# A change to a kernel

A Trainium2 kernel in raw Bass. Each change is traced through the code before it is run; then its result is given, and at the end why.

## The inputs

From the reference program:

~~~python
D_MODEL = 2048
BATCH = 1
SEQ = 256
DEPTH = 1
GDN_HEAD_DIM = 128
GDN_HEADS = D_MODEL // GDN_HEAD_DIM
GDN_WIDTH = GDN_HEADS * GDN_HEAD_DIM
CONV_K = 4
CHUNK = 64
SWA_HEAD_DIM = 64
SWA_Q_HEADS = D_MODEL // SWA_HEAD_DIM
SWA_KV_HEADS = SWA_Q_HEADS // 8
SWA_Q_WIDTH = SWA_Q_HEADS * SWA_HEAD_DIM
SWA_KV_WIDTH = SWA_KV_HEADS * SWA_HEAD_DIM
WINDOW = 128
N_BRANCH = 2
D_FF = 4 * D_MODEL
PROJ_SIZES = (3 * GDN_WIDTH, GDN_WIDTH, GDN_HEADS, GDN_HEADS, SWA_Q_WIDTH, SWA_KV_WIDTH, SWA_KV_WIDTH, N_BRANCH * D_MODEL)
D_IN = 3 * GDN_WIDTH + GDN_WIDTH + 2 * GDN_HEADS + SWA_Q_WIDTH + 2 * SWA_KV_WIDTH + N_BRANCH * D_MODEL
NORM_EPS = 1e-6
kernel_name = "hybrid_gdn_swa_gated_parallel_trunk"
_drawn_inputs = setup_inputs
def setup_inputs(seed: int = 0) -> dict:
    key = jax.random.key(seed)
    ks = jax.random.split(key, 16)
    f32 = jnp.float32
    nrm = lambda k, shape, scale: jax.random.normal(k, shape, f32) * scale
    dt = jnp.exp(jax.random.uniform(ks[5], (DEPTH, GDN_HEADS), f32, np.log(1e-3), np.log(1e-1)))
    return {
        "x": jax.random.normal(ks[0], (BATCH, SEQ, D_MODEL), f32),
        "norm1_g": 1.0 + nrm(ks[1], (DEPTH, D_MODEL), 0.02),
        "w_in": nrm(ks[2], (DEPTH, D_MODEL, D_IN), D_MODEL ** -0.5),
        "conv_w": nrm(ks[3], (DEPTH, CONV_K, 3 * GDN_WIDTH), CONV_K ** -0.5),
        "a_log": jnp.log(jax.random.uniform(ks[4], (DEPTH, GDN_HEADS), f32, 1.0, 16.0)),
        "dt_bias": dt + jnp.log(-jnp.expm1(-dt)),
        "gdn_norm_g": 1.0 + nrm(ks[6], (DEPTH, GDN_HEAD_DIM), 0.02),
        "attn_sinks": nrm(ks[7], (DEPTH, SWA_Q_HEADS), 0.5),
        "w_branch_gdn": nrm(ks[8], (DEPTH, GDN_WIDTH, D_MODEL), GDN_WIDTH ** -0.5),
        "w_branch_swa": nrm(ks[9], (DEPTH, SWA_Q_WIDTH, D_MODEL), SWA_Q_WIDTH ** -0.5),
        "w_out": nrm(ks[10], (DEPTH, D_MODEL, D_MODEL), D_MODEL ** -0.5),
        "norm2_g": 1.0 + nrm(ks[11], (DEPTH, D_MODEL), 0.02),
        "w_ff_up": nrm(ks[12], (DEPTH, D_MODEL, D_FF), D_MODEL ** -0.5),
        "w_ff_down": nrm(ks[13], (DEPTH, D_FF, D_MODEL), D_FF ** -0.5),
        "final_norm_g": 1.0 + nrm(ks[14], (D_MODEL,), 0.02),
    }
def setup_inputs(seed=0):
    import zlib
    import numpy as np
    out = dict(_drawn_inputs(seed))
    spreads = {}
    factors = {'norm1_g': 4.347,
     'gdn_norm_g': 8.0,
     'attn_sinks': 142.203,
     'norm2_g': 12.745,
     'final_norm_g': 21.416}
    for name, (base, spread) in spreads.items():
        noise = np.random.default_rng([zlib.crc32(name.encode()), seed]).standard_normal(out[name].shape)
        drawn = base * np.exp(spread * noise) if base else spread * noise
        out[name] = jnp.asarray(drawn.astype(out[name].dtype))
    for name, factor in factors.items():
        out[name] = (out[name] * factor).astype(out[name].dtype)
    return out
~~~

## The kernel

This version passes the check below. Parts that the changes do not touch are left out, as marked.

~~~python
from contextlib import ExitStack
import concourse.bass as bass
from concourse import mybir
import numpy as np
ALU = mybir.AluOpType
ACT = mybir.ActivationFunctionType
F32 = mybir.dt.float32
F32R = mybir.dt.float32r
AX_X = mybir.AxisListType.X
P = 128
T = 256
NT = T // P
D = 2048
KT = D // P
DFF = 4 * D
NB = 512
HG = 4
NG = 4
C = 64
NCH = T // C
U = NT * HG
HQ = 8
CK = 2
CPO = KT // CK
# ... lines 25 to 27 left out
NEG = -3.0e38
# ... lines 29 to 34 left out
FF_UP, FF_DOWN = 8, 4
CH_FF = OUT_FF * CPO
CH_HALF = FF_UP * CPO + FF_DOWN * 2 * CPO
# ... lines 38 to 55 left out
DVE_CW, DVE_PAR = -23, 0
DVE_TAPS = {ITEM_K: (-5, 0, 4), ITEM_Q: (8, 8, 11), ITEM_V: (30, 31, 31)}
DVE_SILU = {ITEM_K: 5, ITEM_Q: 16, ITEM_V: 33}
DVE_ROWS, DVE_NK, DVE_KK, DVE_EYE, DVE_KQM, DVE_NQ, DVE_VB, DVE_Z = 4, 7, 14, 17, 18, 23, 35, 41
DVE_INV = (20, 21, 29, 31, 34)
# ... lines 61 to 69 stand in the diff
            return where.enter_context(nc.sbuf_tensor(name, shape, dt))
        def sem(name):
            return ctx.enter_context(nc.semaphore(name))
        masks = sb("masks_sb", [P, 4 * P + 12 * C])
        colp = sb("colp_sb", [P, 48 * 4 + 2 * KT + 3])
# ... lines 75 to 83 left out
        xres = sb("xres", [P, NT, D])
        kT = sb("kT", [P, 4, T])
        vs = sb("vs", [P, NT, 4 * C])
        with ExitStack() as first:
            wba = sb("wba", [P, 2 * NB], F32R, first)
        with ExitStack() as mixers:
            og_hi = sb("og_hi", [P, KT, T], F32R, mixers)
            og_lo = sb("og_lo", [P, KT, T], F32R, mixers)
            with ExitStack() as gdn:
# ... lines 93 to 100 left out
                solve = sb("solve", [P, U, 2, C], where=gdn)
                S = sb("S", [P, HG, P], where=gdn)
                scall = sb("scall", [P, 9 * 32], where=gdn)
                scg = sb("scg", [P, 9 * U], where=gdn)
                cwg = sb("cwg", [P, 3, HG, 4], where=gdn)
                rg = sb("rg", [P, 5, 8], where=gdn)
            with ExitStack() as swa:
                os_hi = sb("os_hi", [P, KT, T], F32R, swa)
                os_lo = sb("os_lo", [P, KT, T], F32R, swa)
# ... lines 110 to 118 stand in the diff
                esink = sb("esink", [P, HQ, 2], where=swa)
        with ExitStack() as mlp:
            act_hi = sb("act_hi", [P, 32, T], F32R, mlp)
            act_lo = sb("act_lo", [P, 32, T], F32R, mlp)
            rbuf = sb("rbuf", [P, 2, NT, NB], where=mlp)
            nat = sb("nat", [P, NT, D], where=mlp)
            fgain = sb("fgain_sb", [P, D], where=mlp)
        acc = ctx.enter_context(nc.psum_tensor("acc", [P, 2, NT, NB], F32))
        J = ctx.enter_context(nc.psum_tensor("J", [P, 4, NB], F32))
        ident, tri, chunk_ones, ones = (masks[:, i * P:(i + 1) * P] for i in range(4))
# ... lines 129 to 135 left out
        slopes, sinks = rowp[:, 64:96], rowp[:, 96:128]
# ... lines 137 to 170 left out
        def s_new(hd):
            m, par = divmod(hd, 2)
            return J[:, 1, (2 + m) * P:(3 + m) * P] if par else J[:, 2, m * P:(m + 1) * P]
        def og_head(og, g, hd):
            return og[:, bass.ds(g * HG + hd, 1), :].rearrange("p a (c k) -> p (a c) k", c=NCH)
        uq = zs2[:, 0:U * C].rearrange("p (u c) -> p u c", u=U)
        osq = [mat(i).rearrange("p (h a) c -> p h (a c)", h=HG) for i in (M_KQ, M_AT)]
        def scu(kind):
# ... lines 179 to 184 stand in the diff
        ident_in, colp_in = sem("ident_in"), sem("colp_in")
        params_in, x_in, x_back, raw_in = sem("params_in"), [sem(f"x_in{i}") for i in range(5)], [sem(f"x_back{i}") for i in range(4)], [sem(f"raw_in{i}") for i in range(RING)]
        hi_ready, lo_ready, chunk_used = sem("hi_ready"), sem("lo_ready"), sem("chunk_used")
        ssq_x, sum_link, sum_ready, half_ready, r_x = (
            sem(n) for n in ("ssq_x", "sum_link", "sum_ready", "half_ready", "r_x"))
# ... lines 190 to 209 left out
        kv_a, kv_d, kv_T, kT_done, sq_a, sq_d = (sem(n) for n in ("kv_a", "kv_d", "kv_T", "kT_done", "sq_a", "sq_d"))
        dist_in, q_T, qT_a, qT_d = (sem(n) for n in ("dist_in", "q_T", "qT_a", "qT_d"))
        score_done, bias_done, pick_link, max_link, negm_done, exps_done = (
            sem(n) for n in ("score_done", "bias_done", "pick_link", "max_link", "negm_done", "exps_done"))
        p_T, pT_copied, own_cut, prev_cut, pv_done, l_link, prob_done = (sem(n) for n in ("p_T", "pT_copied", "own_cut", "prev_cut", "pv_done", "l_link", "prob_done"))
        os_hi_done, os_lo_done = sem("os_hi_done"), sem("os_lo_done")
        gate_done, merged, merge_link = sem("gate_done"), sem("merged"), sem("merge_link")
# ... lines 217 to 222 left out
        def _(sp):
            for i in range(4):
                sp.dma_start(raw[:, i], weights[i]).then_inc(raw_in[i], 16)
                for n in ((0, 1) if i == 0 else (i + 1,)):
                    cols = X_COLS[n]
                    sp.dma_start(xres[:, :, cols], x[:, :, cols]).then_inc(x_in[n], 16)
# ... lines 229 to 237 left out
            sp.dma_start(dist[:], dist_d).then_inc(dist_in, 16)
# ... lines 239 to 247 left out
        def _(pe):
            mm, tr = nc.tensor.matmul, nc.tensor.transpose
# ... lines 250 to 255 left out
            def by_halves(c0, par, aT_hi, aT_lo, nch):
                for t in range(NT):
                    for c in range(nch - RING, nch):
                        if t == 0:
                            pe.wait_ge(lo_ready, c0 + (c + 1))
# ... lines 261 to 263 left out
            def output(c0, par, aT_hi, aT_lo, free, jobs=None, nch=CPO, h0=0, before=None, end=None, fine=None):
                for c in range(nch if end is None else end):
                    if before:
                        before(c)
                    pe.wait_ge(lo_ready, c0 + (c + 1))
                    if c == 0:
                        for s_free, v in free:
                            if not isinstance(v, int) or v > 0:
                                pe.wait_ge(s_free, v)
                    for k in range(CK):
                        for t in range(NT):
                            last = product(par, t, aT_hi, aT_lo, c, k, c == 0 and k == 0, c == nch - 1 and k == CK - 1)
                            if k == CK - 1 and t == NT - 1:
                                last.then_inc(chunk_used, 1)
                            if fine:
                                fine(NT * (h0 + c * CK + k) + t)
                        if jobs:
                            jobs(h0 + c * CK + k)
# ... lines 282 to 292 left out
            def turn_group(src, b0, sem_, dst_cols=None):
                for m in range(HG):
                    for t in range(NT):
                        ins = tr(J[:, b0 + m // 2, (m % 2) * T + t * P:(m % 2) * T + (t + 1) * P],
                                 src[:, t, m * P:(m + 1) * P], ident)
                ins.then_inc(sem_, 1)
# ... lines 299 to 350 left out
            def gdn_step(s, g):
                k_step(s, g)
                if s == PE_ROWS:
                    pe.wait_ge(rows_rhs, 2 * g + 1)
                    pe.wait_ge(og_lo_done, 2 * g + 2)
                    mm(J[:, 2], chunk_ones, mat(M_B0), start=True, stop=True).then_inc(rows_done, 1)
# ... lines 357 to 396 left out
                for c in range(NCH):
# ... lines 398 to 421 left out
                    if s == PE_P3[c]:
# ... lines 423 to 425 left out
                        for m in range(2):
                            for par in range(2):
                                r = rows(par)
                                ins = mm(s_new(2 * m + par), kn3[r, 2 * c + m], VO[r, m * P:(m + 1) * P], start=True, stop=True)
                        ins.then_inc(p3_done, 1)
                if s == PE_OT:
                    pe.wait_ge(on_done, g + 1)
                    for u in range(U):
# ... lines 434 to 480 stand in the diff
                    pe.wait_ge(wba_ready, 2)
                    for kt in range(KT):
                        w = slice(kt * 64, (kt + 1) * 64)
                        o = J[0:64, 1, 0:T]
                        mm(o, wba[:, w], hT_hi[:, kt, :], start=(kt == 0), stop=False)
                        ins = mm(o, wba[:, w], hT_lo[:, kt, :], start=False, stop=(kt == KT - 1))
# ... lines 487 to 513 left out
            def turn_pair(k, j, filled, value):
                def job(h):
                    if h == 6:
                        pe.wait_ge(filled, value)
                        for b in range(2):
                            bank(k, 2 * j + b, xres)
                return job
            def window(w, jobs, fine):
                for n in range(4):
                    free = [] if w == 0 and n < 2 else [(rawg_a, 4 * w + (n - 1)), (rawg_d, 4 * w + (n - 1))]
                    turned = turning_x if w == 0 and n == 0 else None
# ... lines 525 to 552 left out
            pe.wait_ge(sq_a, 3)
            pe.wait_ge(sq_d, 3)
            def mix1(j):
                c0 = j * (2 * CPO) + OUT_MIX1 * CPO
                output(c0, 1, hT_hi, hT_lo, [(gate_done, j)], lambda h: swa_step(h, j), h0=0)
# ... lines 558 to 568 stand in the diff
                       turn_pair(2, i - 1, x_added, i) if i else turn_last(1, merged, 8),
                       before=turned_by(1) if i == 0 else None)
            def up_out(p, c0, prev, free, before=None, first=None):
                def job(h):
                    if first is not None:
# ... lines 574 to 580 left out
            for hf in range(2):
                c0, r0, x0 = CH_FF + hf * CH_HALF, FF_UP * hf, 4 + 4 * hf
# ... lines 583 to 604 left out
        def _(act):
            A = nc.scalar.activation
            def split(q, k):
# ... lines 608 to 613 left out
                A(w_hi[:, slot], raw[:, slot], ACT.Copy).then_inc(hi_ready, 1)
            def output(q0, jobs, epilogue, nch=CPO, h0=0, turned=None):
                for c in range(nch):
                    split(q0, c + AHEAD)
                    if turned is not None and c + 2 < CPO:
                        turn(turned, c + 2)
                    for k in range(CK):
                        if jobs:
                            jobs(h0 + c * CK + k)
                epilogue()
# ... lines 624 to 646 left out
            def turn_pair(k, j, then=None):
                def job(h):
                    if h == 6 or h == 10:
                        turn(k, 2 * j + (h - 6) // 4)
                    if then is not None:
                        then(h)
                return job
# ... lines 654 to 659 left out
            def norm_squares(n, g, dst3, i):
                act.wait_ge(back_T, 3 * g + (n + 1))
                for u in range(U):
                    ins = A(dst3[:, u], J[:, BANK[n] + u // HG, (u % HG) * P:(u % HG + 1) * P], ACT.Square,
                            accum_out=rg[:, i, u:u + 1])
# ... lines 665 to 674 left out
            def gdn_step(h, g):
                k_step(h, g)
                if h == ACT_EXP:
                    act.wait_ge(arg_done, g + 1)
                    A(mat(M_X), mat(M_X), ACT.Exp)
                    A(mat(M_U), mat(M_U), ACT.Exp, scale=-1.0).then_inc(exp_done, 1)
# ... lines 681 to 698 left out
                for lv in range(LEVELS):
                    if h == ACT_INV[lv]:
                        act.wait_ge(vpass, LEVELS * g + (lv + 1))
                        A(mat(M_V).rearrange("p (a b) c -> p b a c", b=2),
                          J[:, 0:2, 0:U * C // 2].rearrange("p b (a c) -> p b a c", c=C), ACT.Copy).then_inc(vcopy, 1)
# ... lines 704 to 716 left out
                for c in range(NCH):
                    if h == ACT_VO[c]:
                        act.wait_ge(p2_done, NCH * g + (c + 1))
                        A(VO[:, 0:2 * P], J[:, 1, 0:2 * P], ACT.Copy).then_inc(vo_done, 1)
                        if c == 0:
                            A(vU[:, 0:2 * P], J[:, 3, 0:2 * P], ACT.Copy).then_inc(o_done, 1)
                        else:
                            A(VO[:, 2 * P:4 * P], J[:, 3, 0:2 * P], ACT.Copy).then_inc(vq_done, 1)
                for t in range(NT):
                    if h == ACT_OSQ[t]:
                        act.wait_ge(qt_done, g + 1)
                        act.wait_ge(o_done, NCH * g + (NCH + 2 * t + 2))
                        for u in range(t * HG, (t + 1) * HG):
                            ins = A(osq[t][:, u % HG], qn3[:, u], ACT.Square, accum_out=rg[:, 2, u:u + 1])
                        ins.then_inc(osq_done, 1)
                if h == ACT_OT:
                    act.wait_ge(o_T, g + 1)
                    for b in range(2):
                        src = J[:, 2 + b].rearrange("p (c a k) -> p a c k", c=NCH, a=2)
# ... lines 736 to 769 stand in the diff
            A(part[:, 0, 0:1], stat[:, 4:5], ACT.Copy)
            act.wait_ge(colp_in, 16)
            for k in range(AHEAD):
                split(0, k)
                if k < 2:
# ... lines 775 to 777 left out
            def decay_step(h):
                if h < 2 * 2 * 4 and h % 2 == 0:
# ... lines 780 to 784 left out
                    A(nat1[:, t, w], xres[:, t, w], ACT.Square, accum_out=part[:, t, i:i + 1]).then_inc(ssq_x, 1)
                if h == 17:
                    act.wait_ge(params_in, 48)
                    A(wba_hi, w_ba_sb, ACT.Copy).then_inc(wba_ready, 1)
                if h == 22:
                    act.wait_ge(ba_link, 1)
                    A(tb.rearrange("p (t h) -> p t h", t=NT), ba3[:, :, 0], ACT.Tanh, scale=0.5)
                    A(ea, a_log, ACT.Exp).then_inc(ba_act, 1)
# ... lines 793 to 795 left out
                    A(e, e, ACT.Exp, scale=-1.0).then_inc(ba_act, 1)
                    act.wait_ge(ba_act, 3)
                    A(l, e, ACT.Ln, bias=1.0).then_inc(ba_act, 1)
                if h == 32:
# ... lines 800 to 804 left out
                    A(sc[:, CHDEC0:CHDEC1 + 1].rearrange("p c t h -> p (c t h)"), J[:, 1, 96:160], ACT.Exp).then_inc(ba_act, 1)
                    act.wait_ge(ba_link, 6)
                    A(fl(K_DEC), fl(K_DEC), ACT.Exp).then_inc(ba_act, 1)
            def read(q_end, ops):
                def f():
                    act.wait_ge(chunk_used, RING * q_end)
                    ops()
                return f
            def window(q0, jobs):
                for n in range(4):
                    def ops(n=n):
# ... lines 816 to 825 left out
                        else:
                            A(rawg[:, n, 0], acc[:, n % 2, 0], ACT.Copy, scale=row_scale(0, 0)).then_inc(rawg_a, 1)
                    output(q0 + n * (CPO // RING), jobs, read(q0 + (n + 1) * (CPO // RING), ops), h0=16 * n,
                           turned=0 if q0 == 0 and n == 0 else None)
# ... lines 830 to 847 left out
            for n in range(5):
                def ops(n=n):
                    if n == 0:
# ... lines 851 to 854 left out
                        A(vs[:, 0], acc[:, 0, 0, T:2 * T], ACT.Copy, scale=row_scale(0, 0)).then_inc(kv_a, 1)
                    else:
                        A(xres[:, 0, (n - 1) * NB:n * NB], acc[:, n % 2, 0], ACT.Copy,
                          scale=row_scale(Q_SCALE, 0)).then_inc(sq_a, 1)
                q = (OUT_SWA + n) * (CPO // RING)
                output(q, kv_step, read(q + CPO // RING, ops), h0=16 * n)
            def gate(par, k):
                def ops():
                    if not isinstance(k, int) or k > 0:
                        act.wait_ge(merged, k)
                    for t in range(NT):
                        ins = A(gb[:, t], acc[:, par, t], ACT.Tanh, scale=row_scale(GATE_SCALE, t))
                    ins.then_inc(gate_done, 1)
                return ops
            act.wait_ge(og_lo_done, 2 * NG + 2)
            def mix1(j):
                q = j * 4 + OUT_MIX1 * 2
                output(q, lambda h: swa_step(h, j), read(q + 2, gate(1, j)), h0=0)
# ... lines 873 to 881 stand in the diff
                    if h == 4 and n:
                        act.wait_ge(x_added, first + n)
                        squares(n - 1, dst)
                return job
            for i in range(4):
                output((OUT_WO + i) * 2, turn_pair(2, i - 1, add_squares(i, 0, nat[:, :, 0:NB])) if i else turn_last(1), lambda: None)
# ... lines 888 to 922 left out
            for t in range(NT):
                act.wait_ge(half_added, t + 1)
                A(rbuf[:, 0, t], xres[:, t, 3 * NB:], ACT.Square, accum_out=part[:, t, 3:4]).then_inc(ssq_x, 1)
# ... lines 926 to 928 left out
                A(nat[:, t, w], nat[:, t, w], ACT.Copy, scale=row_scale(2, t)).then_inc(y_act, 1)
# ... lines 930 to 932 left out
        def _(dve):
            V = nc.vector
            tt, ts, stt = V.tensor_tensor, V.tensor_scalar, V.scalar_tensor_tensor
            def split(q, k):
# ... lines 937 to 940 left out
                tt(w_lo[:, slot], raw[:, slot], w_hi[:, slot].bitcast(F32), ALU.subtract).then_inc(lo_ready, 1)
            def output(q0, jobs, epilogue, nch=CPO, h0=0, turned=None):
                for c in range(nch):
                    split(q0, c + AHEAD)
                    if turned is not None and c + 2 < CPO:
                        turn(turned, c + 2)
                    for k in range(CK):
                        if jobs:
                            jobs(h0 + c * CK + k)
                epilogue()
            def turn(k, i):
                hi, lo = (og_hi, og_lo) if k == 1 else (hT_hi, hT_lo)
# ... lines 953 to 974 left out
            def k_step(h, g):
                if h == DVE_CW:
                    V.tensor_copy(cwg[:], conv_w[:, :, bass.ds(g * HG, HG), :]).then_inc(cw_ready, 1)
# ... lines 978 to 983 left out
            def gdn_step(h, g):
                if h == DVE_PAR:
# ... lines 986 to 988 left out
                    V.tensor_copy(scg[:, 0:7 * U].rearrange("p (k m) -> p k m", m=2),
                                  scall[:, 0:7 * 32].rearrange("p (k m) -> p k m", m=8)[:, :, bass.ds(g * 2, 2)]).then_inc(par_ready, 1)
# ... lines 991 to 997 left out
                if h == DVE_NK:
# ... lines 999 to 1001 left out
                    V.reciprocal(rg[:, 4], rg[:, 0]).then_inc(inv_link, 1)
# ... lines 1003 to 1019 left out
                if h == DVE_EYE:
                    dve.wait_ge(xu_link, g + 1)
                    tt(mat(M_X), mat(M_X), over(eye64, U), ALU.add)
                    tt(uq, uq, over(eye64, U), ALU.add).then_inc(u0_ready, 1)
# ... lines 1024 to 1053 left out
                if h == DVE_Z:
                    dve.wait_ge(tanh_done, 4 * g + 4)
                    stt(out=zs2, in0=zs2, scalar=1.0, in1=z_raw, op0=ALU.add, op1=ALU.mult).then_inc(silu_done, 1)
                for lv in range(LEVELS):
                    if h == DVE_INV[lv]:
# ... lines 1059 to 1061 left out
                        if lv < LEVELS - 1:
                            tt(uq, uq, z, ALU.subtract).then_inc(inv_done, 1)
# ... lines 1064 to 1068 left out
                for c in range(NCH):
# ... lines 1070 to 1085 left out
                    if h == DVE_S[c]:
                        dve.wait_ge(p3_done, 3 * g + (c + 1))
                        if c == 0:
                            V.tensor_copy(S[:, 0::2], J[:, 2, 0:2 * P].rearrange("p (m e) -> p m e", m=2))
                            V.tensor_copy(S[:, 1::2], J[:, 1, 2 * P:4 * P].rearrange("p (m e) -> p m e", m=2)).then_inc(s_ready, 1)
# ... lines 1091 to 1096 left out
                if h == DVE_OSUM:
                    dve.wait_ge(osq_done, 2 * g + 2)
                    dve.wait_ge(nq_done, g + 1)
                    stt(out=rg[:, 2], in0=rg[:, 2], scalar=4.0 / P, in1=rg[:, 3], op0=ALU.mult, op1=ALU.add).then_inc(ossq_done, 1)
                if h == DVE_OSCALE:
                    dve.wait_ge(or_done, g + 1)
                    dve.wait_ge(silu_done, 4 * g + 4)
                    for u in range(U):
                        ins = stt(out=qn3[:, u], in0=qn3[:, u], scalar=rg[:, 2, u:u + 1], in1=zs3[:, u], op0=ALU.mult, op1=ALU.mult)
                    ins.then_inc(on_done, 1)
                if h == DVE_OT:
                    dve.wait_ge(o_T, g + 1)
                    for b in range(2):
                        dve.wait_ge(og_hi_done, 2 * g + (b + 1))
                        src = J[:, 2 + b].rearrange("p (c a k) -> p a c k", c=NCH, a=2)
                        for par in range(2):
                            hi, lo = (og_head(o, g, 2 * b + par) for o in (og_hi, og_lo))
# ... lines 1114 to 1146 stand in the diff
                        dve.wait_ge(l_link, j * HQ + (2 * i + 1))
                        V.reciprocal(lsum[:, pair], lsum[:, pair]).then_inc(l_link, 1)
# ... lines 1149 to 1168 stand in the diff
                dve.wait_ge(sum_link, k + 1)
                ts(stat[:, 0:2], stat[:, 0:2], 1.0 / D, EPS, ALU.mult, ALU.add).then_inc(sum_ready, 1)
            def turn_last(k, then=None):
                def job(h):
                    if h == 4 or h == 6:
# ... lines 1174 to 1177 left out
            def turn_pair(k, j):
                def job(h):
                    if h == 6 or h == 10:
                        turn(k, 2 * j + (h - 6) // 4)
                return job
# ... lines 1183 to 1189 left out
            def decay_step(h):
                if h == 15:
                    row_sums(0)
                if h == 17:
                    dve.wait_ge(wba_ready, 1)
                    tt(wba_lo, w_ba_sb, wba_hi.bitcast(F32), ALU.subtract).then_inc(wba_ready, 1)
                if h == 20:
                    dve.wait_ge(ba_done, 1)
                    V.tensor_copy(baT, J[0:64, 1, 0:T]).then_inc(baT_ready, 1)
                if h == 22:
# ... lines 1200 to 1204 left out
                    tt(a2.rearrange("p (t h) -> p t h", t=NT), ba3[:, :, 1], dt_bias.rearrange("p (t h) -> p t h", t=NT),
                       ALU.add).then_inc(ba_link, 1)
                    dve.wait_ge(ba_link, 2)
                    ts(mx, a2, 0.0, None, ALU.max).then_inc(ba_link, 1)
                    dve.wait_ge(ba_act, 4)
                    dve.wait_ge(ba_link, 3)
                    tt(mx, mx, l, ALU.add).then_inc(ba_link, 1)
                    dve.wait_ge(ba_link, 4)
                    stt(out=flat(G), in0=mx, scalar=-1.0, in1=ea, op0=ALU.mult, op1=ALU.mult).then_inc(g_ready, 1)
                    ts(flat(BETA), tb, 0.5, 0.5, ALU.mult, ALU.add)
                    ts(flat(BHALF), tb, 0.25, 0.25, ALU.mult, ALU.add).then_inc(ba_link, 1)
                    dve.wait_ge(g_ready, 1)
                    for ck in range(2):
                        ts(flat(CHDEC0 + ck), flat(G), chunk_sel[:, ck:ck + 1], None, ALU.mult).then_inc(g_ready, 1)
                if h == 32:
                    dve.wait_ge(ba_act, 5)
                    dve.wait_ge(ba_link, 5)
                    tt(flat(K_DEC), J[:, 1, 32:64], flat(DCOL), ALU.subtract).then_inc(ba_link, 1)
                    V.memset(S[:, 0:2], 0.0).then_inc(og_lo_done, 2)
                    V.memset(S[:, 2:4], 0.0).then_inc(o_done, NCH)
# ... lines 1225 to 1239 left out
            def read(q_end, ops):
                def f():
                    dve.wait_ge(chunk_used, RING * q_end)
                    ops()
                return f
            def window(q0, jobs):
                for n in range(4):
                    def ops(n=n):
# ... lines 1248 to 1257 left out
                        else:
                            ts(rawg[:, n, 1], acc[:, n % 2, 1], row_scale(0, 1), None, ALU.mult).then_inc(rawg_d, 1)
                    output(q0 + n * (CPO // RING), jobs, read(q0 + (n + 1) * (CPO // RING), ops), h0=16 * n,
                           turned=0 if q0 == 0 and n == 0 else None)
# ... lines 1262 to 1272 left out
            for n in range(5):
                def ops(n=n):
                    if n == 0:
# ... lines 1276 to 1279 left out
                        ts(vs[:, 1], acc[:, 0, 1, T:2 * T], row_scale(0, 1), None, ALU.mult).then_inc(kv_d, 1)
                    else:
                        ts(xres[:, 1, (n - 1) * NB:n * NB], acc[:, n % 2, 1], row_scale(Q_SCALE, 1), None,
                           ALU.mult).then_inc(sq_d, 1)
                q = (OUT_SWA + n) * (CPO // RING)
                output(q, lambda h: gdn_step(h, NG - 1), read(q + CPO // RING, ops), h0=16 * n)
            for j in range(4):
                q = j * 4 + OUT_MIX1 * 2
                def merge(j=j):
                    dve.wait_ge(gate_done, j + 1)
                    dve.wait_ge(q_T, j + 1)
                    for t in range(NT):
                        ins = stt(out=xres[:, t, bass.ds(j * NB, NB)], in0=gb[:, t], scalar=1.0, in1=acc[:, 0, t],
                                  op0=ALU.add, op1=ALU.mult)
# ... lines 1294 to 1299 stand in the diff
                    dve.wait_ge(gate_done, j + 5)
                    for t in range(NT):
                        ins = stt(out=gb[:, t], in0=gb[:, t], scalar=1.0, in1=acc[:, 0, t], op0=ALU.add, op1=ALU.mult)
                    ins.then_inc(merge_link, 1)
# ... lines 1304 to 1310 stand in the diff
                    def ops():
                        if back is not None:
                            dve.wait_ge(x_back[back], 16)
                        for t in range(NT):
                            dst = xres[:, t, col]
                            ins = tt(dst, dst, acc[:, par, t], ALU.add)
# ... lines 1317 to 1358 left out
            for t in range(NT):
                dve.wait_ge(half_used, t + 1)
                tt(xres[:, t, w3], xres[:, t, w3], acc[:, 1 - (FF_DOWN - 1) % 2, t], ALU.add).then_inc(half_added, 1)
                dve.wait_ge(half_added, t + 1)
                tt(nat[:, t, w3], xres[:, t, w3], fgain[:, w3], ALU.mult).then_inc(nat_link, 1)
                dve.wait_ge(ssq_x, 16 + t)
                V.tensor_reduce(stat[:, t:t + 1], part[:, t], AX_X, ALU.add).then_inc(sum_link, 1)
                dve.wait_ge(sum_link, 3 + t)
                ts(stat[:, t:t + 1], stat[:, t:t + 1], 1.0 / D, EPS, ALU.mult, ALU.add).then_inc(sum_ready, 1)
# ... lines 1368 to 1370 left out
                for i in (0, 1, 3):
                    w = slice(i * NB, (i + 1) * NB)
                    ts(nat[:, t, w], nat[:, t, w], row_scale(2, t), None, ALU.mult).then_inc(y_dve, 1)
        @block.gpsimd
        def _(pool):
            tt, ts = nc.gpsimd.tensor_tensor, nc.gpsimd.tensor_scalar
# ... lines 1377 to 1387 left out
            for k, f in ((Q_SCALE, 0.125), (GATE_SCALE, 0.5)):
                ts(stat[:, 16 + 2 * k:18 + 2 * k], stat[:, 16:18], f, None, ALU.mult).then_inc(r_x, 1)
            def group(g):
# ... lines 1391 to 1394 left out
                tt(mat(M_B0), wide(scu(G), C), over(tri64, U), ALU.mult).then_inc(rows_rhs, 1)
                pool.wait_ge(exp_done, g + 1)
                tt(mat(M_KQ), mat(M_X), over(upi, U), ALU.mult).then_inc(mask_done, 1)
                tt(mat(M_B1), mat(M_X), over(up, U), ALU.mult).then_inc(mask_done, 1)
                tt(mat(M_V), mat(M_U), over(nlow1, U), ALU.mult).then_inc(mask_done, 1)
                pool.wait_ge(beta_done, g + 1)
                tt(mat(M_B0), wide(scu(BETA), C), over(eye64, U), ALU.mult).then_inc(rows_rhs, 1)
                pool.wait_ge(mask_done, 5 * g + 3)
                tt(mat(M_U), mat(M_B1), over(nup1, U), ALU.mult).then_inc(mask_done, 1)
                tt(mat(M_V), mat(M_V), wide(scu(BETA), C), ALU.mult).then_inc(mask_done, 1)
# ... lines 1405 to 1408 left out
                tt(mat(M_B0), mat(M_AT), over(up_level[0], U), ALU.mult).then_inc(bt_ready, 1)
                for lv in range(1, LEVELS):
                    if lv >= 2:
                        pool.wait_ge(vpass, LEVELS * g + (lv - 1))
                    tt(mat(M_B0 + lv % 2), mat(M_AT), over(up_level[lv], U), ALU.mult).then_inc(bt_ready, 1)
# ... lines 1414 to 1416 left out
            for b in range(4):
                pool.wait_ge(turn_T, CPO + 2 * b + 2)
                cols = slice(b * NB, (b + 1) * NB)
                pool.dma_start(xres[:, :, cols], x[:, :, cols]).then_inc(x_back[b], 16)
# ... lines 1421 to 1446 left out
def distances():
    q, k = np.arange(P)[:, None], np.arange(P)[None, :]
    own = np.where(q >= k, k - q, NEG)
    prev = np.where(k > q, k - q - P, NEG)
    return np.concatenate([own, prev, own, q <= k], axis=1).astype(np.float32)
def kernel(**inputs):
# ... lines 1453 to 1485 left out
    slopes = (2.0 ** (-8.0 * _np.arange(1, 33) / 32)).astype(_np.float32)
# ... lines 1487 to 1505 left out
~~~

## The check

Each version is built for the chip and then run in the instruction-level simulator with its race detector on. The run must end, and the outputs must be finite and agree with the reference within bounds. A version can fail by a data race, a semaphore race, a deadlock, NaN or inf, wrong values, a read of memory that it has not written, or a refusal by the build. The simulator fills memory that was never written with NaN and refuses most reads of bytes that still belong to an earlier tile. The race detector takes semaphore waits and drains, with what follows from them, as order. Queue order serves between TensorE's matmuls and transposes, except in the row-tile case below; on another engine it does not order a compute instruction's write after an earlier compute instruction's read, whatever the distance. It also counts as data races, when nothing orders them, two engines on one PSUM bank and 32-partition quadrant, reads included; two matmuls from different row tiles of one tiling mode into one bank and quadrant; and two Pool instructions in which different Q7 cores both read or both write the same 16 partitions, the cores being counted from each operand's start partition. A wait on an engine's compute instruction covers its earlier compute instructions. Most reads of SBUF or PSUM bytes last written under another tensor's name are refused, padding included.

## Change 1, to the kernel above

~~~diff
--- before.py
+++ after.py
@@ -61,9 +61,10 @@
 DVE_RH, DVE_O, DVE_S = (None, 44, 51, 53), (None, 44, 52, 55), (38, 44, 52, None)
 DVE_OSUM, DVE_OSCALE, DVE_OT = 56, 56, 63
 STEPS, HALVES = 64, 128
-PAIRS = HQ // 2
-SCORE, EXPS, PNORM = (4, 11, 17, 23), (6, 13, 19, 25), (9, 15, 21, 26)
-PTURN, PV = (11, 17, 23, 29), (17, 23, 29, 31)
+PAIRS, QUADS = HQ // 2, HQ // 4
+SWA_MIXED, SWA_TURN = (2, 18), (13, 29)
+BIAS, EXPS, PNORM = (2, 5, 18, 21), (4, 7, 20, 23), (8, 11, 24, 27)
+OS_HI, OS_LO = (8, 24), (9, 25)
 def hybrid_trunk(nc, x, weights, w_ba, colp_d, rowp_d, masks_d, dist_d, fgain_d, out):
     with ExitStack() as ctx:
         def sb(name, shape, dt=F32, where=ctx):
@@ -110,9 +111,9 @@
                 gb = sb("gb", [P, NT, NB], where=swa)
                 qTs = sb("qTs", [P, 4, T], where=swa)
                 dist = sb("dist_sb", [P, 4 * P], where=swa)
-                sbuf_s = sb("sbuf_s", [P, 2, 3 * P], where=swa)
-                prob = sb("prob", [P, 2, 2 * P], where=swa)
-                probT = sb("probT", [P, 2, 3 * P], where=swa)
+                sbuf_s = sb("sbuf_s", [P, 4, 3 * P], where=swa)
+                prob = sb("prob", [P, 4, 2 * P], where=swa)
+                probT = sb("probT", [P, 4, 3 * P], where=swa)
                 rmax = sb("rmax", [P, HQ, 2], where=swa)
                 negm = sb("negm", [P, HQ, 2], where=swa)
                 lsum = sb("lsum", [P, HQ, 2], where=swa)
@@ -179,6 +180,8 @@
             return scg[:, kind * U:(kind + 1) * U]
         def wide(a, n):
             return a.unsqueeze(2).broadcast_to([a.shape[0], a.shape[1], n])
+        def spare(t):
+            return J[:, t::2, 2 * P:4 * P]
         def over(a, n):
             return a.unsqueeze(1).broadcast_to([a.shape[0], n, a.shape[1]])
         X_COLS = (slice(0, NB // 2), slice(NB // 2, NB), *(slice(i * NB, (i + 1) * NB) for i in range(1, 4)))
@@ -434,47 +437,57 @@
                         c, m = divmod(u, 2)
                         ins = tr(J[:, 2 + m, c * P:(c + 1) * P], qn3[:, u], ident)
                     ins.then_inc(o_T, 1)
+            def turn_q(j):
+                pe.wait_ge(sq_a, j + 1)
+                pe.wait_ge(sq_d, j + 1)
+                for m in range(HG):
+                    for t in range(NT):
+                        ins = tr(J[:, 2 * (m % 2) + m // 2, (2 + t) * P:(3 + t) * P],
+                                 xres[:, t, j * NB + m * P:j * NB + (m + 1) * P], ident)
+                ins.then_inc(q_T, 1)
+            def values(n):
+                j = n // QUADS
+                pe.wait_ge(pT_copied, n + 1)
+                pe.wait_ge(prev_cut, n + 1)
+                for a in range(2):
+                    for t in range(NT):
+                        for s in range(t + 1):
+                            for pb in range(2):
+                                ins = mm(J[pb * C:(pb + 1) * C, 2 * a + t, 3 * P:4 * P], vs[:, s, j * C:(j + 1) * C],
+                                         probT[:, 2 * a + pb, (t + s) * P:(t + s + 1) * P], start=(s == 0), stop=(s == t))
+                ins.then_inc(pv_done, 1)
+            def scores(n):
+                j, q = divmod(n, QUADS)
+                pe.wait_ge(qT_a, j + 1)
+                pe.wait_ge(qT_d, j + 1)
+                for a in range(2):
+                    for pb in range(2):
+                        r = slice(pb * C, pb * C + C)
+                        mm(J[:, 2 * a + pb, 0:P], qTs[r, 2 * q + a, 0:P], kT[r, j, 0:P], start=True, stop=True)
+                        ins = mm(J[:, 2 * a + pb, P:3 * P], qTs[r, 2 * q + a, P:T], kT[r, j], start=True, stop=True)
+                ins.then_inc(score_done, 1)
+            def turn_probs(n):
+                pe.wait_ge(prob_done, 2 * n + 2)
+                pe.wait_ge(os_lo_done, n)
+                for a in range(2):
+                    for t in range(NT):
+                        for pb in range(2):
+                            ins = tr(J[:, 2 * a + t, pb * P:(pb + 1) * P], prob[:, 2 * a + pb, t * P:(t + 1) * P], ident)
+                ins.then_inc(p_T, 1)
             def swa_step(h, j):
-                if h == 3:
-                    pe.wait_ge(sq_a, j + 1)
-                    pe.wait_ge(sq_d, j + 1)
-                    pe.wait_ge(os_lo_done, PAIRS * j)
-                    turn_group(xres[:, :, j * NB:(j + 1) * NB], 0, q_T)
-                for i in range(PAIRS):
-                    if h == PV[i]:
-                        pe.wait_ge(pT_copied, PAIRS * j + (i + 1))
-                        pe.wait_ge(prev_cut, PAIRS * j + (i + 1))
-                        pe.wait_ge(bias_done, PAIRS * j + min(i + 2, PAIRS))
-                        if i:
-                            pe.wait_ge(os_lo_done, PAIRS * j + i)
-                        for t in range(NT):
-                            for s in range(t + 1):
-                                for pb in range(2):
-                                    ins = mm(J[pb * C:(pb + 1) * C, t, 3 * P:4 * P], vs[:, s, j * C:(j + 1) * C],
-                                             probT[:, pb, (t + s) * P:(t + s + 1) * P], start=(s == 0), stop=(s == t))
-                        ins.then_inc(pv_done, 1)
-                for i in range(PAIRS):
-                    if h == PTURN[i]:
-                        pe.wait_ge(prob_done, PAIRS * j + (i + 1))
-                        if i:
-                            pe.wait_ge(pT_copied, PAIRS * j + i)
-                            pe.wait_ge(prev_cut, PAIRS * j + i)
-                        for t in range(NT):
-                            for pb in range(2):
-                                ins = tr(J[:, 2 + t, pb * P:(pb + 1) * P], prob[:, pb, t * P:(t + 1) * P], ident)
-                        ins.then_inc(p_T, 1)
-                for i in range(PAIRS):
-                    if h == SCORE[i]:
-                        if i == 0:
-                            pe.wait_ge(qT_a, j + 1)
-                            pe.wait_ge(qT_d, j + 1)
-                        else:
-                            pe.wait_ge(bias_done, PAIRS * j + i)
-                        for pb in range(2):
-                            r = slice(pb * C, pb * C + C)
-                            mm(J[:, pb, 0:P], qTs[r, i, 0:P], kT[r, j, 0:P], start=True, stop=True)
-                            ins = mm(J[:, pb, P:3 * P], qTs[r, i, P:T], kT[r, j], start=True, stop=True)
-                        ins.then_inc(score_done, 1)
+                if j == 0 and h == 0:
+                    turn_q(0)
+                for q in range(QUADS):
+                    n = QUADS * j + q
+                    if h == SWA_MIXED[q]:
+                        if n:
+                            values(n - 1)
+                        if n < 4 * QUADS:
+                            scores(n)
+                    if h == SWA_TURN[q]:
+                        turn_probs(n)
+                        if q == QUADS - 1 and j < 3:
+                            turn_q(j + 1)
             def decay_step(h):
                 if h == 19:
                     pe.wait_ge(params_in, 48)
@@ -558,11 +571,14 @@
                 output(c0 + CPO, 0, og_hi, og_lo, [(sq_a, 4), (sq_d, 4), (merged, j)], lambda h: swa_step(h, j), h0=16)
             for j in range(4):
                 mix1(j)
+            def last_values(h):
+                if h == SWA_MIXED[0]:
+                    values(4 * QUADS - 1)
             for j in range(4):
                 c0 = j * (2 * CPO) + OUT_MIX2 * CPO
                 output(c0, 1, hT_hi, hT_lo, [(gate_done, j + 4)],
-                       turn_pair(1, j - 1, merged, 4 + j) if j else None)
-                output(c0 + CPO, 0, os_hi, os_lo, [(merged, j + 4), (os_lo_done, 4 * PAIRS)])
+                       turn_pair(1, j - 1, merged, 4 + j) if j else last_values)
+                output(c0 + CPO, 0, os_hi, os_lo, [(merged, j + 4), (os_lo_done, 4 * QUADS)])
             for i in range(4):
                 free = [(gate_done, 8)] if i == 0 else [(merged, 8)] if i == 1 else [(x_added, i - 1)]
                 output((OUT_WO + i) * CPO, 1 - i % 2, og_hi, og_lo, free,
@@ -736,34 +752,44 @@
                         for par in range(2):
                             ins = A(og_head(og_hi, g, 2 * b + par), src[:, 1 - par], ACT.Copy, scale=gdn_gain)
                         ins.then_inc(og_hi_done, 1)
+            def take_q(j):
+                act.wait_ge(q_T, j + 1)
+                A(qTs[:, 0:2].rearrange("p a (t q) -> p a t q", t=NT), spare(0).rearrange("p a (t q) -> p a t q", t=NT),
+                  ACT.Copy).then_inc(qT_a, 1)
+            def take_values(n):
+                act.wait_ge(pv_done, n + 1)
+                act.wait_ge(bias_done, min(2 * n + 4, 4 * PAIRS))
+                for a in range(2):
+                    ins = A(os_hi[:, 2 * n + a].rearrange("p (t q) -> p t q", t=NT), J[:, 2 * a:2 * a + 2, 3 * P:4 * P], ACT.Copy)
+                ins.then_inc(os_hi_done, 1)
             def swa_step(h, j):
-                if h == 3:
-                    act.wait_ge(q_T, j + 1)
-                    A(qTs[:, 0:2], J[:, 0].rearrange("p (a t) -> p a t", a=2), ACT.Copy).then_inc(qT_a, 1)
+                if j == 0 and h == 0:
+                    take_q(0)
                 for i in range(PAIRS):
+                    n, a = divmod(PAIRS * j + i, 2)
                     if h == EXPS[i]:
                         act.wait_ge(negm_done, PAIRS * j + (i + 1))
-                        if i:
-                            act.wait_ge(p_T, PAIRS * j + i)
+                        if n:
+                            act.wait_ge(p_T, n)
                         for pb in range(2):
-                            s = 2 * i + pb
-                            A(prob[:, pb, 0:P], sbuf_s[:, pb, 0:P], ACT.Exp, bias=negm[:, s, 0:1], accum_out=lsum[:, s, 0:1])
-                            A(prob[:, pb, P:2 * P], sbuf_s[:, pb, P:2 * P], ACT.Exp, bias=negm[:, s, 1:2],
+                            s, w = 2 * i + pb, 2 * a + pb
+                            A(prob[:, w, 0:P], sbuf_s[:, w, 0:P], ACT.Exp, bias=negm[:, s, 0:1], accum_out=lsum[:, s, 0:1])
+                            A(prob[:, w, P:2 * P], sbuf_s[:, w, P:2 * P], ACT.Exp, bias=negm[:, s, 1:2],
                               accum_out=lsum[:, s, 1:2])
                             ins = A(esink[:, s], negm[:, s], ACT.Exp, bias=sinks[:, j * HQ + s:j * HQ + s + 1])
                         ins.then_inc(exps_done, 1)
-                for i in range(PAIRS):
-                    if h == PTURN[i]:
-                        act.wait_ge(p_T, PAIRS * j + (i + 1))
-                        if i or j:
-                            act.wait_ge(pv_done, PAIRS * j + i)
-                        A(probT[:, :, 0:P], J[:, 2, 0:2 * P].rearrange("p (b q) -> p b q", b=2), ACT.Copy).then_inc(pT_copied, 1)
-                for i in range(PAIRS):
-                    if h == PV[i]:
-                        act.wait_ge(pv_done, PAIRS * j + (i + 1))
-                        act.wait_ge(bias_done, PAIRS * j + min(i + 3, PAIRS))
-                        A(os_hi[:, bass.ds(PAIRS * j + i, 1), :].rearrange("p a (t q) -> p (a t) q", t=NT),
-                          J[:, 0:2, 3 * P:4 * P], ACT.Copy).then_inc(os_hi_done, 1)
+                for q in range(QUADS):
+                    n = QUADS * j + q
+                    if h == OS_HI[q] and n:
+                        take_values(n - 1)
+                    if h == SWA_TURN[q]:
+                        act.wait_ge(p_T, n + 1)
+                        if n:
+                            act.wait_ge(pv_done, n)
+                        A(probT[:, :, 0:P].rearrange("p (a b) q -> p a b q", a=2),
+                          J[:, 0::2, 0:2 * P].rearrange("p a (b q) -> p a b q", b=2), ACT.Copy).then_inc(pT_copied, 1)
+                        if q == QUADS - 1 and j < 3:
+                            take_q(j + 1)
             act.dma_start(masks[:, 0:P], masks_d[:, 0:P]).then_inc(ident_in, 16)
             act.dma_start(colp[:], colp_d).then_inc(colp_in, 16)
             act.wait_ge(half_ready, 1)
@@ -873,9 +899,12 @@
                 output(q + 2, lambda h: swa_step(h, j), lambda: None, h0=16)
             for j in range(4):
                 mix1(j)
+            def last_values(h):
+                if h == OS_HI[0]:
+                    take_values(4 * QUADS - 1)
             for j in range(4):
                 q = j * 4 + OUT_MIX2 * 2
-                output(q, turn_pair(1, j - 1) if j else None, read(q + 2, gate(1, j + 4)))
+                output(q, turn_pair(1, j - 1) if j else last_values, read(q + 2, gate(1, j + 4)))
                 output(q + 2, None, lambda: None)
             def add_squares(n, first, dst):
                 def job(h):
@@ -1114,33 +1143,44 @@
                             ins = stt(out=lo, in0=src[:, 1 - par], scalar=gdn_gain, in1=hi.bitcast(F32),
                                       op0=ALU.mult, op1=ALU.subtract)
                         ins.then_inc(og_lo_done, 1)
+            def take_q(j):
+                dve.wait_ge(q_T, j + 1)
+                V.tensor_copy(qTs[:, 2:4].rearrange("p a (t q) -> p a t q", t=NT),
+                              spare(1).rearrange("p a (t q) -> p a t q", t=NT)).then_inc(qT_d, 1)
+            def take_values(n):
+                dve.wait_ge(os_hi_done, n + 1)
+                for a in range(2):
+                    hi, lo = (o[:, 2 * n + a].rearrange("p (t q) -> p t q", t=NT) for o in (os_hi, os_lo))
+                    ins = tt(lo, J[:, 2 * a:2 * a + 2, 3 * P:4 * P], hi.bitcast(F32), ALU.subtract)
+                ins.then_inc(os_lo_done, 1)
             def swa_step(h, j):
-                if h == 3:
-                    dve.wait_ge(q_T, j + 1)
-                    V.tensor_copy(qTs[:, 2:4], J[:, 1].rearrange("p (a t) -> p a t", a=2)).then_inc(qT_d, 1)
+                if j == 0 and h == 0:
+                    take_q(0)
                 for i in range(PAIRS):
-                    pair = slice(2 * i, 2 * i + 2)
-                    if h == SCORE[i]:
-                        dve.wait_ge(score_done, PAIRS * j + (i + 1))
+                    pair, a = slice(2 * i, 2 * i + 2), i % 2
+                    two = slice(2 * a, 2 * a + 2)
+                    if h == BIAS[i]:
+                        dve.wait_ge(score_done, QUADS * j + i // 2 + 1)
                         if i == 0:
                             dve.wait_ge(dist_in, 16)
-                        else:
-                            dve.wait_ge(exps_done, PAIRS * j + i)
+                        if PAIRS * j + i > 1:
+                            dve.wait_ge(exps_done, PAIRS * j + i - 1)
                         for pb in range(2):
-                            ins = stt(out=sbuf_s[:, pb], in0=dist[:, 0:3 * P], scalar=slopes[:, j * HQ + 2 * i + pb:j * HQ + 2 * i + pb + 1],
-                                      in1=J[:, pb, 0:3 * P], op0=ALU.mult, op1=ALU.add)
+                            ins = stt(out=sbuf_s[:, 2 * a + pb], in0=dist[:, 0:3 * P],
+                                      scalar=slopes[:, j * HQ + 2 * i + pb:j * HQ + 2 * i + pb + 1],
+                                      in1=J[:, 2 * a + pb, 0:3 * P], op0=ALU.mult, op1=ALU.add)
                         ins.then_inc(bias_done, 1)
                         dve.wait_ge(bias_done, PAIRS * j + (i + 1))
-                        tt(sbuf_s[:, :, P:2 * P], sbuf_s[:, :, P:2 * P], sbuf_s[:, :, 2 * P:3 * P], ALU.max).then_inc(pick_link, 1)
+                        tt(sbuf_s[:, two, P:2 * P], sbuf_s[:, two, P:2 * P], sbuf_s[:, two, 2 * P:3 * P], ALU.max).then_inc(pick_link, 1)
                         dve.wait_ge(pick_link, PAIRS * j + (i + 1))
-                        V.tensor_reduce(rmax[:, pair], sbuf_s[:, :, 0:2 * P].rearrange("p s (a k) -> p s a k", a=2), AX_X,
+                        V.tensor_reduce(rmax[:, pair], sbuf_s[:, two, 0:2 * P].rearrange("p s (a k) -> p s a k", a=2), AX_X,
                                         ALU.max).then_inc(max_link, 1)
                         dve.wait_ge(max_link, PAIRS * j + (i + 1))
                         for n in (2 * i, 2 * i + 1):
                             ins = ts(negm[:, n], rmax[:, n], sinks[:, j * HQ + n:j * HQ + n + 1], -1.0, ALU.max, ALU.mult)
                         ins.then_inc(negm_done, 1)
                 for i in range(PAIRS):
-                    pair = slice(2 * i, 2 * i + 2)
+                    pair, a = slice(2 * i, 2 * i + 2), i % 2
                     if h == PNORM[i]:
                         dve.wait_ge(exps_done, PAIRS * j + (i + 1))
                         tt(lsum[:, pair], lsum[:, pair], esink[:, pair], ALU.add).then_inc(l_link, 1)
@@ -1149,20 +1189,24 @@
                         dve.wait_ge(l_link, j * HQ + (2 * i + 2))
                         for pb in range(2):
                             for t, keys in ((0, slice(0, P)), (1, slice(P, 2 * P))):
-                                ins = ts(prob[:, pb, keys], prob[:, pb, keys], lsum[:, 2 * i + pb, t:t + 1], None, ALU.mult)
+                                ins = ts(prob[:, 2 * a + pb, keys], prob[:, 2 * a + pb, keys], lsum[:, 2 * i + pb, t:t + 1], None,
+                                         ALU.mult)
                         ins.then_inc(prob_done, 1)
-                    if h == PTURN[i]:
-                        dve.wait_ge(p_T, PAIRS * j + (i + 1))
-                        dve.wait_ge(pv_done, PAIRS * j + i)
-                        turned = J[:, 3, 0:2 * P].rearrange("p (b q) -> p b q", b=2)
-                        tt(probT[:, :, 2 * P:3 * P], turned, over(dist[:, 3 * P:4 * P], 2), ALU.mult).then_inc(own_cut, 1)
-                        dve.wait_ge(own_cut, PAIRS * j + (i + 1))
-                        tt(probT[:, :, P:2 * P], turned, probT[:, :, 2 * P:3 * P], ALU.subtract).then_inc(prev_cut, 1)
-                    if h == PV[i]:
-                        dve.wait_ge(os_hi_done, PAIRS * j + (i + 1))
-                        hi, lo = (o[:, bass.ds(PAIRS * j + i, 1), :].rearrange("p a (t q) -> p (a t) q", t=NT)
-                                  for o in (os_hi, os_lo))
-                        tt(lo, J[:, 0:2, 3 * P:4 * P], hi.bitcast(F32), ALU.subtract).then_inc(os_lo_done, 1)
+                for q in range(QUADS):
+                    n = QUADS * j + q
+                    if h == OS_LO[q] and n:
+                        take_values(n - 1)
+                    if h == SWA_TURN[q]:
+                        dve.wait_ge(p_T, n + 1)
+                        dve.wait_ge(pv_done, n)
+                        turned = J[:, 1::2, 0:2 * P].rearrange("p a (b q) -> p a b q", b=2)
+                        cut = probT[:].rearrange("p (a b) q -> p a b q", a=2)
+                        own = dist[:, 3 * P:4 * P].unsqueeze(1).unsqueeze(1).broadcast_to([P, 2, 2, P])
+                        tt(cut[:, :, :, 2 * P:3 * P], turned, own, ALU.mult).then_inc(own_cut, 1)
+                        dve.wait_ge(own_cut, n + 1)
+                        tt(cut[:, :, :, P:2 * P], turned, cut[:, :, :, 2 * P:3 * P], ALU.subtract).then_inc(prev_cut, 1)
+                        if q == QUADS - 1 and j < 3:
+                            take_q(j + 1)
             def row_sums(k):
                 dve.wait_ge(ssq_x, 4 * k + 8)
                 V.tensor_reduce(stat[:, 0:2], part[:], AX_X, ALU.add).then_inc(sum_link, 1)
@@ -1294,6 +1338,9 @@
                     ins.then_inc(merged, 1)
                 output(q, lambda h, j=j: swa_step(h, j), lambda: None, h0=0)
                 output(q + 2, lambda h, j=j: swa_step(h, j), read(q + 4, merge), h0=16)
+            def last_values(h):
+                if h == OS_LO[0]:
+                    take_values(4 * QUADS - 1)
             for j in range(4):
                 q = j * 4 + OUT_MIX2 * 2
                 def merge(j=j):
@@ -1304,7 +1351,7 @@
                     dve.wait_ge(merge_link, j + 1)
                     dst = xres[:, :, j * NB:(j + 1) * NB]
                     tt(dst, dst, gb[:], ALU.add).then_inc(merged, 1)
-                output(q, turn_pair(1, j - 1) if j else None, lambda: None)
+                output(q, turn_pair(1, j - 1) if j else last_values, lambda: None)
                 output(q + 2, None, read(q + 4, merge))
             def add_x(col, back=None):
                 def make(par):
~~~

### Trace

1. Hunks in order.
- Constants: per-pair schedule becomes per-quad (`QUADS` = 2, `SWA_MIXED` = (2, 18), `SWA_TURN` = (13, 29)).
- Buffers: `sbuf_s`, `prob`, `probT` go from 2 to 4 slots.
- `spare(t)`: banks t and t+2 of `J`, columns 2P:4P.
- PE: `turn_q`, `values`, `scores`, `turn_probs` on all four `J` banks. The old waits on `os_lo_done`, `bias_done`, `pT_copied` and `prev_cut` are regrouped. A `last_values` job runs in mix2.
- ACT: `take_q`, `take_values`, widened probability copy, `last_values`.
- DVE: the same helpers, bias and cut over four slots, `last_values`.

2. Space. Growth is 3072 + 2048 + 3072 = 8192 bytes. The swa scope is 16 + 16 + 4 + 4 + 2 + 6 + 4 + 6 = 58 KiB plus small tiles, on top of 32 KiB for `og_hi`/`og_lo`: about 90 KiB. The mlp scope in the same place takes 32 + 32 + 8 + 16 + 8 = 96 KiB, so the peak need not rise from this.

3. Layout of q. `tr(J[:, 2 * (m % 2) + m // 2, (2 + t) * P:...` puts m = 0, 1, 2, 3 in banks 0, 2, 1, 3. ACT's `spare(0)` reads banks 0 and 2 into `qTs[:, 0:2]`; DVE's `spare(1)` reads banks 1 and 3 into `qTs[:, 2:4]`. The indices agree with `qTs[r, 2 * q + a]`, and the two readers are on different banks.

4. First trip, j = 0. At h = 0 PE does `turn_q(0)`. Were the last gdn reads of `J` finished? DVE's `DVE_OT` = 63 lies in output n = 3 (h 48 to 63), before that output's `sq_d` increment to 3, and PE has waited for `sq_d` 3. DVE's step itself follows `og_hi_done`, so ACT's reads are covered too. The unprinted kv copies cannot be judged. At h = 2, n = 0: `scores(0)` waits `qT_a` and `qT_d` 1, so the q copies precede its writes. DVE's bias waits `score_done` 1 for i = 0 and i = 1; both use banks already complete.

5. `turn_probs(0)` at h = 13 waits `prob_done` 2. DVE raises that after both biases, so PE's writes to columns 0:2P follow the bias reads. ACT then reads banks 0 and 2 after `p_T` 1, DVE banks 1 and 3. The next PE use is at h = 18: `values(0)` waits `pT_copied` 1 and `prev_cut` 1, which end both readers.

6. Values, n = 0. `values(0)` writes 3P:4P, then `scores(1)` writes 0:3P. ACT's `take_values(0)` waits `pv_done` 1 and `bias_done` min(4, 16) = 4, so the scores of quad 1 are written and DVE has read them. DVE's subtraction waits `os_hi_done` 1. `turn_probs(1)` waits `os_lo_done` 1. Each of PE, ACT and DVE takes the banks in turn here.

7. Row tiles in `scores`: pb = 0 contracts rows 0:64 into banks 0 and 2, pb = 1 rows 64:128 into banks 1 and 3. Two row tiles never share a bank inside one call. `values` contracts 128 rows.

8. Last turn of j = 0, h = 29, n = 1. PE runs `turn_probs(n)` and then at once `turn_q(j + 1)`. The transposes of `turn_probs(1)` end in `ins.then_inc(p_T, 1)`, giving `p_T` = 2. That releases ACT's `A(probT[:, :, 0:P]..., J[:, 0::2, 0:2 * P]...)`, reading banks 0 and 2, and DVE's two `tt` over `turned`, reading banks 1 and 3. What holds `turn_q(1)` until those reads end?

9. Its only waits are `pe.wait_ge(sq_a, j + 1)` and `pe.wait_ge(sq_d, j + 1)`, here the value 2. PE already waited for 3 of each before mix1. For j + 1 = 3 the value is 4, raised in the SWA projection loops, which ACT and DVE leave before any `swa_step`. Neither increment comes after a probability copy. `pT_copied` 2 and `prev_cut` 2 are waited for only in `values(1)`, at h = 2 of the next j.

10. So `turn_q(1)` writes columns 2P:4P of banks 0, 2, 1, 3 on all 128 partitions while ACT reads columns 0:2P of banks 0 and 2 and DVE reads banks 1 and 3. The bytes are disjoint, but the Trainium skill's PSUM page states that a PE write and a ScalarE or VectorE read in one bank and quadrant collide at any address. The check counts this pair as a race. PE, ACT and DVE are separate queues, so nothing else orders them. Same at j = 1 and j = 2.

11. A second place: at h = 2 of j = 1 PE runs `values(1)` before `scores(2)`. `values(1)` writes 3P:4P of all banks, where `turn_q(1)` left the t = 1 half of q. It waits `pT_copied` 2 and `prev_cut` 2, which both precede `take_q(1)` on their engines. `qT_a` is waited for only in `scores`. The next chunk's `lo_ready` might order it, depending on `AHEAD`, a value not printed; this one stays open.

12. Remaining reuse. `sbuf_s` slots: bias pair i waits `exps_done` 4j + i − 1, which covers pair i − 2. `prob` slots: exponentials wait `p_T` n, so quad n − 1 is turned. `probT`: both writers wait `pv_done` n. `merge(j)` overwrites the q columns after `q_T` j + 1. These hold.

13. Progress and operands. `prob_done` comes at h = 11 and 27, before turns at 13 and 29; `last_values` raises `pv_done` to 8 and `os_lo_done` to 8 = `4 * QUADS`, before the os product. No cyclic wait shows. The DVE cut has one PSUM input and patterns of partition plus three dims; `own` is a broadcast SBUF read.

14. Weighing. The unordered bank sharing at h = 29 follows from printed lines alone and occurs at every j below 3. The overwrite in step 11 depends on an unseen constant and would also be a race. Deadlock, space and values show nothing earlier. The forecast is a data race, on `J` between `turn_q(1)` and the probability copies of quad 1.

Verdict before the run: it fails with a data race (chance of passing: 5 in 100).

### Result

The version failed with a data race.

~~~text
PsumBankConflict: PSUM bank conflict (core 0): Activation READ(J) and the earlier PE WRITE(J) both use PSUM bank 4, partitions 0-31, and nothing orders them: the earlier instruction is PE instruction #3985 and engine Activation is only synchronized with PE instructions through #3983.
Prior Instruction I-4699 :  PE Matmult out=[dt.float32@J_set+384:[[2048, 128], [1, 128]]] in=[dt.float32@masks_sb_set:[[1280, 128], [1, 128]], dt.float32@xres_set+2560:[[4096, 128], [1, 128]]] start_tensor_calc=True stop_tensor_calc=True is_transpose=True tile_size=(128, 128) tile_position=(0, 0) 
Current Instruction I-10781 : ACT Activation wait:S[pv_done]>=1 out=[dt.float32@probT_set:[[1536, 128], [384, 4], [1, 128]]] in=[dt.float32@J_set:[[2048, 128], [1024, 2], [1, 256]], 0, 1, 0] func=ActivationFunctionType.Copy  update:S[pT_copied]++1
~~~

## Trying a fix

Steps 8 to 10 found this fault. The PE write I-4699 at `J_set+384` is a transpose of `turn_q(1)`, reading `xres`; the ACT read I-10781 is quad 1's probability copy, synchronised only through #3983, before #3985. Step 11's overwrite in `values(1)` is the same slip and also needs a wait.

~~~diff
--- before.py
+++ after.py
@@ -439,4 +439,7 @@
                     ins.then_inc(o_T, 1)
             def turn_q(j):
+                if j:
+                    pe.wait_ge(pT_copied, QUADS * j)
+                    pe.wait_ge(prev_cut, QUADS * j)
                 pe.wait_ge(sq_a, j + 1)
                 pe.wait_ge(sq_d, j + 1)
@@ -481,4 +484,6 @@
                     n = QUADS * j + q
                     if h == SWA_MIXED[q]:
+                        pe.wait_ge(qT_a, j + 1)
+                        pe.wait_ge(qT_d, j + 1)
                         if n:
                             values(n - 1)
~~~

`turn_q(1)` now follows both readers at count 2, and `values(1)` follows both q copies. No cycle arises: each copy needs only `p_T` and an earlier `pv_done`, and each q copy only `q_T`. By the declarations `probT` now ends near 90 KiB into the mixers region, past the 88 KiB where `fgain` starts. If its left-out load is not ordered after the last `values`, a hidden race may show. That is the main risk. Chance of passing: 77 in 100.

The patched version passed the check.

The pass confirms that the waits on `pT_copied` and `prev_cut` close the reported fault; the patched version was not run on a chip. It cures, giving up the overlap of `turn_q(j + 1)` with the probability copies. No run tested the `SWA_MIXED` hunk alone: "also needs a wait" is a guess, since `AHEAD` is unprinted. The forecast's "needs only `p_T` and an earlier `pv_done`" omits `own_cut`, which DVE's second step awaits. The feared `fgain` race did not show.

## Why change 1 failed

The deciding rule, one bank and quadrant for one engine at a time whatever the bytes, is on the Trainium skill's PSUM page and in the check. That page has the chip raise `PSUM_COLLISION` and return wrong data, so overlap there is harmful (not run).

Before the change, the q transposes came at h = 3 behind `os_lo_done` at `PAIRS * j`. That count follows the value products, which wait for `pT_copied` and `prev_cut`, so both probability readers had ended. The old q transposes also wrote banks 0 and 1 of `J`, while the turned probabilities lay in banks 2 and 3.

The trace in hindsight. The forecast was right, and by the right cause. Steps 8 to 10 decided it, and they hold. The message confirms the pair for ACT; the matching DVE pair on banks 1 and 3 follows from the code but is not named.

Step 1 is loose in one place: it says that PE's old `bias_done` waits are regrouped, but PE's new code has none, and the `prob_done` wait in `turn_probs` stands in for them.

Step 11 rested on `AHEAD`, which is not printed, and the runs do not settle it. The patched version closes that doubt anyway: PE waits for `qT_a` and `qT_d` at j + 1 before `values(n - 1)`. Step 4 left the unprinted kv copies unjudged.

To carry over. When an engine gets more PSUM work after the instruction whose increment releases PSUM accesses on other engines, check that a wait before that work covers those accesses, or that those accesses themselves wait for that work, in every bank and 32-partition quadrant that it touches, even where the columns are disjoint.
